# A change to a kernel

A Trainium2 kernel in raw Bass. Each change is traced through the code before it is run; then its result is given, and at the end why.

## The inputs

From the reference program:

~~~python
D_MODEL = 1024
BATCH = 1
SEQ = 128
DEPTH = 2
DEC_BATCH = 1
DEC_SEQ = 512
PAST_LEN = 128
GRID_W = 64
N_EVEN = (DEPTH + 1) // 2
N_ODD = DEPTH // 2
EPS = 1e-6
Q_BLOCK = 128
ROPE_BASE = 10000.0
B_HEADS = 8
B_KV_HEADS = 2
B_HEAD_DIM = 64
A_HEADS = 4
A_QK_DIM = 64
A_V_DIM = 128
A_CHUNK = 64
EVEN_IN = B_HEADS * B_HEAD_DIM + 2 * B_KV_HEADS * B_HEAD_DIM + A_HEADS * (2 * A_QK_DIM + 2 * A_V_DIM) + 4 * A_HEADS
EVEN_MIX = B_HEADS * B_HEAD_DIM + A_HEADS * A_V_DIM
C_HEADS = 8
C_Q_LORA = 384
C_KV_LORA = 256
C_NOPE = 64
C_ROPE = 32
C_V = 64
D_RNN = 512
RG_BLOCKS = 8
RG_BW = D_RNN // RG_BLOCKS
RG_C = 8.0
CONV_W = 4
CONV_LEFT = 2
ODD_IN = C_Q_LORA + C_KV_LORA + C_ROPE + 2 * D_RNN
ODD_MIX = C_HEADS * C_V + D_RNN
N_EXPERTS = 16
EXPERT_FF = 512
EC_CAPACITY = 2
kernel_name = 'hybrid_diffusion_prefix_step'
~~~

The reference program's inputs, by name, type and shape:

~~~text
x_prompt: float32 [1, 128, 1024]
x_sample: float32 [1, 512, 1024]
state_mlstm_C: float32 [1, 1, 2, 4, 64, 128]
state_mlstm_n: float32 [1, 1, 2, 4, 64]
state_mlstm_m: float32 [1, 1, 2, 4]
cache_gqa_k: float32 [1, 1, 128, 2, 64]
cache_gqa_v: float32 [1, 1, 128, 2, 64]
cache_mla_ckv: float32 [1, 1, 128, 256]
cache_mla_krope: float32 [1, 1, 128, 32]
state_rglru_h: float32 [1, 1, 2, 512]
c: float32 [1, 1024]
c_ctx: float32 [1024]
norm1_w: float32 [2, 1024]
norm2_w: float32 [2, 1024]
final_norm_w: float32 [1024]
ada_w: float32 [2, 1024, 6144]
ada_b: float32 [2, 6144]
ev_w_in: float32 [1, 1024, 2320]
ev_w_out: float32 [1, 1024, 1024]
gqa_q_norm: float32 [1, 64]
gqa_k_norm: float32 [1, 64]
mlstm_gate_b: float32 [1, 16]
mlstm_norm_w: float32 [1, 512]
od_w_in: float32 [1, 1024, 1696]
od_w_out: float32 [1, 1024, 1024]
mla_q_norm: float32 [1, 384]
mla_kv_norm: float32 [1, 256]
mla_w_uq: float32 [1, 384, 768]
mla_w_ukv: float32 [1, 256, 1024]
rg_conv_w: float32 [1, 4, 512]
rg_conv_b: float32 [1, 512]
rg_wa: float32 [1, 2, 8, 64, 64]
rg_ba: float32 [1, 2, 512]
rg_wx: float32 [1, 2, 8, 64, 64]
rg_bx: float32 [1, 2, 512]
rg_lambda: float32 [1, 2, 512]
router_w: float32 [2, 1024, 16]
exp_w_gate: float32 [2, 16, 1024, 512]
exp_w_up: float32 [2, 16, 1024, 512]
exp_w_down: float32 [2, 16, 512, 1024]
~~~

## The kernel

This version passes the check below. Parts that the changes do not touch are left out, as marked.

~~~python
import itertools
import math
from contextlib import ExitStack
import concourse.bass as bass
from concourse import mybir
F32 = mybir.dt.float32
F32R = mybir.dt.float32r
U32 = mybir.dt.uint32
I32 = mybir.dt.int32
BF16 = mybir.dt.bfloat16
ALU = mybir.AluOpType
ACT = mybir.ActivationFunctionType
AX = mybir.AxisListType
P = 128
D = 1024
KD = D // P
NS, NP = 512, 128
NT = NS + NP
TILES = NT // P
ST = NS // P
PT = ST
# ... lines 22 to 32 left out
CH, CQL, CKVL, CNOPE, CROPE, CV = 8, 384, 256, 64, 32, 64
CQK = CNOPE + CROPE
DR, RGB, RGW = 512, 8, 64
ODD_IN = CQL + CKVL + CROPE + 2 * DR
ODD_TOK = CQL + CKVL + CROPE
NE, FF = 16, 512
CAPS, CAPP = NS * 2 // NE, NP * 2 // NE
CAP = CAPS + CAPP
FB = FF // P
class Steps:
    def __init__(self, eng, sem):
        self.eng, self.sem, self.n = eng, sem, 0
    def __call__(self, ins):
        self.n += 1
        ins.then_inc(self.sem, 1)
        return self.n
    def wait(self):
        self.eng.wait_ge(self.sem, self.n)
    def link(self, ins):
        self(ins)
        self.wait()
# ... lines 54 to 68 left out
def build(nc, A, O):
    ctx = ExitStack()
    with ctx:
        place = {}
        def sb(name, shape, dt=F32):
            t = ctx.enter_context(nc.sbuf_tensor(name, shape, dt))
            place[name] = nc.sbuf_base - 4 * math.prod(shape[1:])
            return t
# ... lines 77 to 79 left out
        def sem(name):
            in_use.append(nc.alloc_semaphore(name))
            return in_use[-1]
# ... lines 83 to 86 left out
        def dram(name, shape):
            return nc.dram_tensor(name, shape, F32, kind="Internal").ap()
        x_rows = dram("x_rows", [NT, D])
        xm_rows = dram("xm_rows", [NT, D])
        mod_rows = dram("mod_rows", [2, 2, 6 * D])
        ring = sb("ring", [P, 6, 4096])
        xT = sb("xT", [P, KD, NT])
        xr = sb("xr", [P, TILES, D])
        proj = sb("proj", [P, TILES, PROJ_W])
        ident = sb("ident", [P, P])
        small = sb("small", [P, 640])
        hold = sb("hold", [P, 2, D])
        psum = ctx.enter_context(nc.psum_tensor("psum", [P, 8, 512], F32))
        def bank(n, w=512):
            return psum[:, n, 0:w]
# ... lines 102 to 113 left out
        xm = sb("xm", [P, 2, D])
# ... lines 115 to 172 left out
                    own = Steps(dve, s["own"])
# ... lines 174 to 176 left out
                    dve.sem_inc(s["rows"], 1)
# ... lines 178 to 204 left out
        XM = Carve(xm[:, :, :].rearrange("p a b -> p (a b)"))
        tabs, wqk, kc = XM(ST, 2, BD), XM(2, BD), XM(P)
# ... lines 207 to 215 left out
        ML_AT = R2.at
# ... lines 217 to 227 left out
        def values_of(t, lo=0, n=AH):
            return proj[:, t, C_VA + 129 * lo:C_VA + 129 * (lo + n)].rearrange("p (h e) -> p h e", e=AV + 1)
        def front(x_in, w_in):
# ... lines 231 to 241 left out
            UB = 4
            N = NCUT * TILES
# ... lines 244 to 436 left out
                    own = Steps(act, s["aown"])
# ... lines 438 to 514 left out
                    own = Steps(dve, s["own"])
# ... lines 516 to 532 left out
                            dve.tensor_tensor(low[:, k:k + 2, :], raw[:, k:k + 2, :], high[:, k:k + 2, :], ALU.subtract).then_inc(s["wlow"], 1)
# ... lines 534 to 547 left out
                            dve.tensor_scalar(proj[:, t, C_KA:C_KA + 256], src[:, 0:256], AQ ** -0.5, None, ALU.mult).then_inc(s["half"], 1)
# ... lines 549 to 583 left out
                            dve.sem_inc(s["S"], 1)
# ... lines 585 to 671 left out
                            dve.sem_inc(s["rows"], 1)
# ... lines 673 to 682 left out
                        pool.tensor_tensor(xm[:, t % 2, :], xm[:, t % 2, :], shift[t // ST], ALU.add).then_inc(s["xm"], 1)
# ... lines 684 to 700 left out
        def mlstm():
# ... lines 702 to 714 left out
            HA = proj[:, :, C_VA:C_VA + AH * AV]
            OA = proj[:, :, C_OA:C_OA + AH * AV]
# ... lines 717 to 726 left out
            with nc.Block("mlstm") as block:
# ... lines 728 to 860 left out
                def _(dve):
                    own = Steps(dve, s["own"])
# ... lines 863 to 913 left out
                        dve.tensor_reduce(ssq[:, 4 * t:4 * t + 4], sq.rearrange("p (h d) -> p h d", d=AV), AX.X, ALU.add).then_inc(s["ssq"], 1)
# ... lines 915 to 929 left out
                    for t in range(TILES):
                        dve.wait_ge(s["ow"], t + 1)
                        for h in range(AH):
                            sl = slice(h * AV, (h + 1) * AV)
                            ins = dve.scalar_tensor_tensor(out=HA[:, t, sl], in0=HA[:, t, sl], scalar=rs[:, 4 * t + h:4 * t + h + 1], in1=OA[:, t, sl],
# ... lines 935 to 947 left out
        def attention(name, heads, scale, q_of, k_of, v_of, slots, tmp, extra=None):
# ... lines 949 to 953 left out
            units = [(h, t) for h in range(heads) for t in range(TILES)]
            wide = [t < ST for _, t in units]
            N = len(units)
# ... lines 957 to 962 left out
            def rows(u):
# ... lines 964 to 972 left out
            with nc.Block(name) as block:
# ... lines 974 to 978 left out
                def _(pe):
                    def turn(u):
# ... lines 981 to 1025 left out
                    own = Steps(dve, s["own"])
# ... lines 1027 to 1094 left out
        gate = sb("gate", [CAP, NE])
# ... lines 1096 to 1098 left out
        def out_loads(l, w_out, s):
            def issue(sp):
                sp.dma_start(wv, w_out.rearrange("(k p) n -> p k n", p=P)).then_inc(s["w"], 16)
                for t in range(TILES):
                    if l:
                        src = x_rows[t * P:(t + 1) * P, :]
                    else:
                        src = A["x_sample"][0, t * P:(t + 1) * P, :] if t < ST else A["x_prompt"][0]
# ... lines 1107 to 1110 left out
        EXPERT_W = ("exp_w_gate", "exp_w_up", "exp_w_down")
        EXPERT_ORDER = [(0, 0), (1, 0)]
# ... lines 1113 to 1115 left out
        PLACE_OF = {w: m for m, w in enumerate(EXPERT_ORDER)}
        NSLOT, NHIGH, HW = 8, 6, 2048
        SLOT_AT = (4, 5, 2, 3, 0, 1, 6, 7)
# ... lines 1119 to 1121 left out
        wlow = [nc.alloc_sbuf_tensor_at(f"wlow{i}", [P, 4096], F32R, offset=place["ring"] + 4 * 4096 * SLOT_AT[i]) for i in range(NSLOT)]
        def load_weights(sp, l, m, ready):
            n, e = EXPERT_ORDER[m]
            src = A[EXPERT_W[n]][l, e].rearrange("(p k) n -> p (k n)", p=P)
# ... lines 1126 to 1128 left out
        def out_and_route(l, early, ready):
# ... lines 1130 to 1134 left out
            junk = cs(D)
            rw = cs(KD, NE)
            g = cs(512)
            g2 = cs(2, 512)
# ... lines 1139 to 1143 left out
            ssq, rstd, mxs, sums = small[:, 0:5], small[:, 8:13], small[:, 16:21], small[:, 24:29]
# ... lines 1145 to 1147 left out
            with nc.Block(f"out_{l}") as block:
# ... lines 1149 to 1171 left out
                def _(pe):
# ... lines 1173 to 1187 left out
                    def turn(t):
# ... lines 1189 to 1195 left out
                    def logits(t):
                        pe.wait_ge(s["copied"], 2 * t + 2)
                        dst = lg[0][:, t * NE:(t + 1) * NE] if t < ST else lg[1]
# ... lines 1199 to 1228 left out
                    own = Steps(dve, s["own"])
# ... lines 1230 to 1244 left out
                        dve.tensor_tensor(xm[:, t % 2, :], xm[:, t % 2, :], mods[:, t // ST, 0, :], ALU.add).then_inc(s["xm"], 1)
# ... lines 1246 to 1277 left out
                        dve.tensor_tensor(wv_low[:, 2 * q:2 * q + 2, :], wv[:, 2 * q:2 * q + 2, :], wv_high[:, 2 * q:2 * q + 2, :], ALU.subtract).then_inc(s["wlow"], 1)
# ... lines 1279 to 1313 left out
                def _(pool):
# ... lines 1315 to 1318 left out
                    for h in range(2):
                        half = slice(h * 512, (h + 1) * 512)
# ... lines 1321 to 1324 left out
                    pool.tensor_tensor(xm[:, PT % 2, :], xm[:, PT % 2, :], mods[:, 1, 0, :], ALU.add).then_inc(s["xm"], 1)
                @block.scalar
                def _(act):
                    def root(t):
# ... lines 1329 to 1357 left out
                    for h in range(2):
                        act.wait_ge(s["mm"], 2 * PT + h + 1)
                        act.activation(g2[:, h, :], bank((2 * PT + h) % 4), ACT.Copy).then_inc(s["pt"], 1)
                        if h == 0:
                            exponent(0)
                    root(PT)
                    turn_copy(PT)
# ... lines 1365 to 1371 stand in the diff
            xg = cs(2, D)
            hid = cs(FF)
            cr = Carve(proj_r, cs.at)
            xgT = cr(2, KD, CAP)
            high = [cr(HW) for _ in range(2)]
            high += [hold_r, xm_r, xr_r[:, TILES * D - HW:]]
            ye = modrow[:, :, :].rearrange("p a n -> p (a n)")
# ... lines 1379 to 1384 left out
            def low_of(m, h):
                return wlow[m % NSLOT][:, h * HW:(h + 1) * HW]
            with nc.Block(f"experts_{l}") as block:
                @block.sync
                def _(sp):
                    for m in range(6, NSLOT):
# ... lines 1391 to 1404 stand in the diff
                        if e >= 2:
                            pool.wait_ge(s["xT"], 2 * (e - 1))
# ... lines 1407 to 1417 stand in the diff
                    gather(1)
                    for e in range(NE):
                        if e + 2 < NE:
# ... lines 1421 to 1424 left out
                    pool.wait_ge(s["sc"], 16 * NE)
                @block.tensor
                def _(pe):
                    def turn(e):
# ... lines 1429 to 1476 left out
                    for e in range(NE):
# ... lines 1478 to 1481 left out
                        if e + 1 < NE:
                            turn(e + 1)
                        if e:
# ... lines 1485 to 1490 stand in the diff
                        act.wait_ge(ready[m % NSLOT], 16 * (m // NSLOT + 1))
                        for h in range(2):
                            if m >= 3:
                                act.wait_ge(s["mm"] if h else s["half"], m - 2)
                            act.activation(high_of(m, h), raw_of(m, h), ACT.Copy).then_inc(s["high"], 1)
                    def turn_high(e):
                        if e:
                            act.wait_ge(s["mm"], PLACE_OF[1, e - 1] + 1)
# ... lines 1499 to 1511 left out
                    def weigh(e):
                        act.wait_ge(s["mm"], PLACE_OF[2, e] + 1)
                        if e:
                            act.wait_ge(s["sc"], 16 * e)
                        for c in range(2):
                            act.activation(ye[0:CAP, c * 512:(c + 1) * 512], bank(4 + c)[0:CAP, :], ACT.Copy, scale=gate[:, e:e + 1]).then_inc(s["ys"], 1)
# ... lines 1518 to 1520 left out
                    for e in range(NE):
# ... lines 1522 to 1528 left out
                        if e + 1 < NE:
                            weights_high(PLACE_OF[0, e + 1])
                            turn_high(e + 1)
                            weights_high(PLACE_OF[1, e + 1])
# ... lines 1533 to 1539 stand in the diff
                        for h in range(2):
                            dve.wait_ge(s["high"], 2 * m + h + 1)
                            dve.tensor_tensor(low_of(m, h), raw_of(m, h), high_of(m, h), ALU.subtract).then_inc(s["low"], 1)
                    def turn_low(e):
                        for h in range(2):
                            dve.wait_ge(s["xH"], 2 * e + h + 1)
                            dve.tensor_tensor(xgT[:, 1, 4 * h:4 * h + 4, :], bank(h)[:, 0:4 * CAP].rearrange("p (k c) -> p k c", k=4),
                                              xgT[:, 0, 4 * h:4 * h + 4, :], ALU.subtract).then_inc(s["xL"], 1)
# ... lines 1548 to 1557 left out
                    for e in range(NE):
# ... lines 1559 to 1561 left out
                        if e + 1 < NE:
                            weights_low(PLACE_OF[0, e + 1])
                        hidden(e)
                        if e + 1 < NE:
                            turn_low(e + 1)
# ... lines 1567 to 1572 stand in the diff
        XS, XPR = 2, NS + 5
        CW, CP = XPR + NP - XS, XPR - XS
        xp = pc(4, XL)
        xg = pc(4, NT)
# ... lines 1577 to 1581 left out
        wuq = Carve(ringf)(3, CH * CQK)
# ... lines 1583 to 1594 left out
        MLA_TOP = 16896
        Qr = Carve(ringf, MLA_TOP)(TILES, CH * CQK)
        xrc = Carve(xr[:, :, :].rearrange("p a b -> p (a b)"))
# ... lines 1598 to 1634 stand in the diff
                return n + 1 - sum(by_dve[:n + 1])
            def dve_done(n):
                return sum(by_dve[:n + 1])
            def parcol(nm, i):
# ... lines 1639 to 1659 stand in the diff
            plan += [("qt", n) for n in range(2 * TILES)]
            def tc_done(i):
                return 2 + 3 * i
            with nc.Block("odd_front") as block:
                @block.sync
# ... lines 1665 to 1680 stand in the diff
                        for kind, nm in enumerate(("rg_wa", "rg_wx")):
                            for r in range(2):
                                b4 = rgbd.rearrange("p (d w f) n -> p d w f n", d=2, w=2)
                                sp.dma_start(b4[r * 64:r * 64 + 64, d, kind, :, r * 64:r * 64 + 64],
                                             A[nm][0, d].rearrange("(f r) a b -> r a f b", r=2)[r]).then_inc(s["rg"], 16)
# ... lines 1686 to 1700 left out
                    sp.dma_start(O[8][0, 0], po[:, PT, KR0:KR0 + CROPE]).then_inc(s["out"], 16)
# ... lines 1702 to 1705 left out
                    sp.wait_ge(s["out"], 16 * 2)
                    sp.wait_ge(s["outh"], 16 * 2)
# ... lines 1708 to 1719 stand in the diff
                        i = WOF[what]
                        w, w_low = odd_w[i][1:3]
                        if what[0] == "x":
                            lo, width = SPANS[span]
                            st, st_low = ([x[:, k, t * P:(t + 1) * P] for k in range(KD)] for x in (w, w_low))
                            mv, mv_low = [xTh[:, k, lo:lo + width] for k in range(KD)], [xTl[:, lo // P:(lo + width) // P, k, :] for k in range(KD)]
                            pe.wait_ge(s["xlow"], TILES if span else ST)
                        else:
# ... lines 1728 to 1739 stand in the diff
                        mm.then_inc(s["mm"], 1)
                    def gates_of(f):
                        if f == 0:
                            pe.wait_ge(s["rg"], 16 * 8)
                        pe.wait_ge(s["conv"], f + 1)
# ... lines 1745 to 1781 left out
                    def keys_values(n):
# ... lines 1783 to 1789 left out
                        for k in range(2):
                            if n < 8:
                                j, c = n // 2, n % 2
                                lo, w = (0, 512) if c == 0 else (512, 256)
# ... lines 1794 to 1797 left out
                    def turn_query(n):
# ... lines 1799 to 1802 left out
                            pe.wait_ge(s["qtc"], n - 3)
                        for h in range(4):
# ... lines 1805 to 1814 stand in the diff
                        elif what == "gate":
                            gates_of(n)
# ... lines 1817 to 1825 left out
                def _(act):
                    own = Steps(act, s["aown"])
                    def root(t):
                        act.wait_ge(x_in[t], 16)
# ... lines 1830 to 1844 stand in the diff
                        what, t, span = units[n]
                        if by_dve[n]:
                            return
# ... lines 1848 to 1854 stand in the diff
                            width = ODD_CUTS[2][1]
                            dst = po[:, t, 512:ODD_TOK]
                        else:
                            dst = xg[:, t, lo:lo + width]
                        act.activation(dst, bank(n % UB, width), ACT.Copy).then_inc(s["act"], 1)
                    def sigmoids(f):
                        for d in range(2):
                            for kind in range(2):
# ... lines 1863 to 1865 left out
                                dst = (Rt, It)[kind][2 * f + d]
                                bias = parcol(("rg_ba", "rg_bx")[kind], 4 * d + f)
# ... lines 1868 to 1877 left out
                    def keys_values(n):
                        act.wait_ge(s["kvmm"], n + 1)
                        b = n % 4
                        if n < 8:
                            j, c = n // 2, n % 2
                            lo, w = (0, 512) if c == 0 else (512, 256)
                            own(act.activation(kT2[0:64, 2 * j, lo:lo + w], psum[0:64, b, 0:w], ACT.Copy))
                            act.activation(kT2[0:64, 2 * j + 1, lo:lo + w], psum[64:128, b, 0:w], ACT.Copy).then_inc(s["mc"], 1)
                        else:
                            if n == 8:
# ... lines 1888 to 1911 stand in the diff
                            sc = sp_[:, 4 * d + f:4 * d + f + 1]
                            own.link(act.activation(th[n], Rt[n], ACT.Tanh, scale=sc))
                            act.activation(Rt[n], Rt[n], ACT.Exp, scale=sc).then_inc(s["ex"], 1)
                        elif what == "sq":
                            act.wait_ge(s["dve"], dve_done(N - 1))
                            act.wait_ge(s["act"], act_done(PO1_END - 1))
# ... lines 1918 to 1941 left out
                        elif what == "qt":
# ... lines 1943 to 1947 left out
                            act.activation(qT2[0:CQK, 4 * c:4 * c + 4, t * P:(t + 1) * P], psum[0:CQK, 4 + n % 4, :].rearrange("p (h c) -> p h c", h=4),
                                           ACT.Copy).then_inc(s["qtc"], 1)
                @block.vector
                def _(dve):
                    own = Steps(dve, s["own"])
                    def apply(t):
                        dve.wait_ge(s["turned"], t + 1)
# ... lines 1955 to 1989 stand in the diff
                        own.link(dve.tensor_scalar(xc[f], xp[:, f, 0:CW], parcol("rg_conv_w", f), parcol("rg_conv_b", f), ALU.mult, ALU.add))
                        for w in range(1, 4):
                            own.link(dve.scalar_tensor_tensor(out=xc[f], in0=xp[:, f, w:w + CW], scalar=parcol("rg_conv_w", 4 * w + f),
                                                              in1=xc[f], op0=ALU.mult, op1=ALU.add))
                        dve.sem_inc(s["conv"], 1)
                    def norms():
                        dve.wait_ge(s["tabs"], 16 * 4)
# ... lines 1997 to 2010 left out
                    def scan(n):
# ... lines 2012 to 2021 left out
                    def rotate(t):
# ... lines 2023 to 2030 left out
                                own(dve.tensor_tensor(quarters(b3, "h")[:, :, a, u, :], quarters(q3, "h")[:, :, a, 1 - u, :],
                                                      sn[:, a, u, :].unsqueeze(1).to_broadcast([P, CH, 8]), ALU.mult))
# ... lines 2033 to 2048 stand in the diff
                            conv(n)
                        elif what == "tanh":
# ... lines 2051 to 2054 left out
                            dve.scalar_tensor_tensor(out=th[n], in0=tq, scalar=1.0, in1=th[n], op0=ALU.add, op1=ALU.mult).then_inc(s["b"], 1)
# ... lines 2056 to 2083 left out
                        pool.tensor_tensor(xT[:, 4 + f, :], xg[:, f, :], th[2 * f], ALU.mult).then_inc(s["sum"], 1)
        def final_norm():
# ... lines 2086 to 2088 left out
            nw, junk = cs(D), cs(D)
            ssq, rstd = small[:, 0:TILES], small[:, 8:8 + TILES]
            with nc.Block("final_norm") as block:
                @block.sync
                def _(sp):
# ... lines 2094 to 2096 left out
                    for t in range(TILES):
                        sp.wait_ge(s["y"], t + 1)
                        dst = O[1][0, t * P:(t + 1) * P, :] if t < ST else O[0][0]
# ... lines 2100 to 2110 left out
                    own = Steps(dve, s["own"])
# ... lines 2112 to 2129 left out
        def even_values(h, t, j):
# ... lines 2131 to 2133 left out
            return proj[:, (j - 1) if t < ST else PT, C_VB + g * 64:C_VB + g * 64 + 64]
        early = {n: sem("e0_" + n) for n in ("w", "gm", "x")}
        tmp = Carve(ringf, ML_AT)
        slots = [proj[:, :, 0:512], proj[:, :, C_QA:C_QA + 512], tmp(TILES, NS), tmp(TILES, NS)]
        attention("gqa", BH, BD ** -0.5, lambda h, t: qT[64 * (h // 4):64 * (h // 4) + 64, h % 4, t * P:(t + 1) * P],
# ... lines 2139 to 2145 stand in the diff
        early = {n: sem("e1_" + n) for n in ("w", "gm", "x")}
        tmp = Carve(ringf, MLA_TOP)
        slots = SLOT_C + [tmp(TILES, NS), tmp(TILES, NS)]
        attention("mla", CH, CQK ** -0.5, lambda h, t: qT2[0:CQK, h, t * P:(t + 1) * P],
                  lambda h, t: kT2[0:CQK, h, 0:NT] if t < ST else kT2[0:CQK, h, NT:NT + P],
# ... lines 2151 to 2157 stand in the diff
    def rope(half):
        inv = (np.float32(10000.0) ** (-np.arange(half, dtype=np.float32) / np.float32(half))).astype(np.float32)
        t = np.arange(NS)
# ... lines 2161 to 2186 left out
def kernel(**inputs):
# ... lines 2188 to 2191 left out
    arrays, A = {}, {}
    for name, a in [*inputs.items(), *tables().items()]:
        a = np.ascontiguousarray(a)
        arrays[f"in_{name}_dram"] = a
        A[name] = nc.dram_tensor(f"in_{name}_dram", a.shape, mybir.dt.from_np(a.dtype), kind="ExternalInput").ap()
    O = [nc.dram_tensor(f"out_{i}_dram", shape, F32, kind="ExternalOutput").ap() for i, shape in enumerate(OUTS)]
# ... lines 2198 to 2200 left out
~~~

## The check

Each version is built for the chip and then run in the instruction-level simulator with its race detector on. The run must end, and the outputs must be finite and agree with the reference within bounds. A version can fail by a data race, a semaphore race, a deadlock, NaN or inf, wrong values, a read of memory that it has not written, or a refusal by the build. The simulator fills memory that was never written with NaN and refuses most reads of bytes that still belong to an earlier tile.

## Change 1, to the kernel above

~~~diff
--- before.py
+++ after.py
@@ -1365,7 +1365,7 @@
                     exponent(1)
         def experts(l, ready, following):
             s = {n: sem(f"x{l}_{n}") for n in ("g2", "gat0", "gat1", "xT", "xH", "xL", "hs", "hid", "hT", "hH", "hL",
-                                              "ys", "ye", "sc", "high", "low", "half", "mm", "next")}
+                                              "ys", "ye", "sc", "high", "low", "half", "mm", "last")}
             M = len(EXPERT_ORDER)
             cs = Carve(projf)
             g2 = cs(D)
@@ -1391,14 +1391,13 @@
                         load_weights(sp, l, m, ready)
                     for cond, lo, hi in ((0, 0, CAPS), (1, CAPS, CAP)):
                         sp.dma_start(g2[lo:hi, :], mod_rows[l, cond:cond + 1, 5 * D:6 * D].to_broadcast([hi - lo, D])).then_inc(s["g2"], 16)
+                    if following:
+                        following["sync_first"](sp)
                     for m in range(NSLOT, M):
                         sp.wait_ge(s["mm"], m - NSLOT + 1)
                         load_weights(sp, l, m, ready)
-                    for (dst, src), used in zip(following, (M - NSLOT + 1, M - NSLOT + 2, M - NSLOT + 5)):
-                        sp.wait_ge(s["mm"], used)
-                        sp.dma_start(dst, src).then_inc(s["next"], 16)
                     if following:
-                        sp.wait_ge(s["next"], 16 * len(following))
+                        following["sync_last"](sp, s["mm"])
                 @block.gpsimd
                 def _(pool):
                     def gather(e):
@@ -1407,11 +1406,14 @@
                         pool.indirect_dma_start(xg[0:CAP, e % 2, :], None, xm_rows,
                                                 bass.IndirectOffsetOnAxis(ap=idx[:, e:e + 1], axis=0)).then_inc(s[f"gat{e % 2}"], 16)
                     def scatter(e):
-                        pool.wait_ge(s["ys"], 2 * (e + 1))
                         if e == 0:
                             pool.wait_ge(s["g2"], 32)
-                        pool.tensor_tensor(ye[0:CAP, :], ye[0:CAP, :], g2[0:CAP, :], ALU.mult).then_inc(s["ye"], 1)
-                        pool.wait_ge(s["ye"], e + 1)
+                        if e < NE - 1:
+                            pool.wait_ge(s["ys"], 2 * (e + 1))
+                            pool.tensor_tensor(ye[0:CAP, :], ye[0:CAP, :], g2[0:CAP, :], ALU.mult).then_inc(s["ye"], 1)
+                        else:
+                            pool.wait_ge(s["last"], 2)
+                        pool.wait_ge(s["ye"], min(e + 1, NE - 1))
                         pool.indirect_dma_start(x_rows, bass.IndirectOffsetOnAxis(ap=idx[:, e:e + 1], axis=0), ye[0:CAP, :], None,
                                                 compute_op=ALU.add).then_inc(s["sc"], 16)
                     gather(0)
@@ -1485,6 +1487,8 @@
                             down(e - 1)
                     turn_hidden(NE - 1)
                     down(NE - 1)
+                    if following:
+                        following["tensor_last"](pe)
                 @block.scalar
                 def _(act):
                     def weights_high(m):
@@ -1533,7 +1537,8 @@
                     weights_high(PLACE_OF[2, NE - 1])
                     weigh(NE - 2)
                     hidden_high(NE - 1)
-                    weigh(NE - 1)
+                    if following:
+                        following["scalar_last"](act, s["mm"])
                 @block.vector
                 def _(dve):
                     def weights_low(m):
@@ -1567,6 +1572,17 @@
                             weights_low(PLACE_OF[1, e + 1])
                     weights_low(PLACE_OF[2, NE - 1])
                     hidden_low(NE - 1)
+                    if following:
+                        following["vector_before"](dve)
+                    dve.wait_ge(s["mm"], PLACE_OF[2, NE - 1] + 1)
+                    dve.wait_ge(s["g2"], 32)
+                    dve.wait_ge(s["sc"], 16 * (NE - 1))
+                    for c in range(2):
+                        part = slice(c * 512, (c + 1) * 512)
+                        dve.scalar_tensor_tensor(out=ye[0:CAP, part], in0=bank(4 + c)[0:CAP, :], scalar=gate[:, NE - 1:NE], in1=g2[0:CAP, part],
+                                                 op0=ALU.mult, op1=ALU.mult).then_inc(s["last"], 1)
+                    if following:
+                        following["vector_last"](dve)
         pc = Carve(projf)
         po = pc(TILES, ODD_TOK)
         XL = NT + 6
@@ -1598,37 +1614,96 @@
         cqT, ckvT = xrc(3, NT), xrc(2, NT + P)
         xtc = Carve(xT[:, 0:4, :].rearrange("p a b -> p (a b)"))
         ra, rb = xtc(ST, CH * CROPE), xtc(ST, CH * CROPE)
+        ROWS = [("rg_conv_w", 16), ("rg_conv_b", 4), ("rg_ba", 8), ("rg_bx", 8), ("rg_lambda", 8), ("state_rglru_h", 8)]
+        NROW = 5 * KD + sum(c for _, c in ROWS)
+        row_at = dict(zip([nm for nm, _ in ROWS], itertools.accumulate([5 * KD] + [c for _, c in ROWS])))
+        keep = sb("keep", [P, 272])
+        prow, par, sp_ = keep[0:NROW, 0:128], keep[:, 128:128 + NROW], keep[:, 224:232]
+        e_, z_, z2, p_ = (keep[:, 232 + 8 * i:240 + 8 * i] for i in range(4))
         ODD_CUTS = [(ODD_TOK, 512, 4 * 4096, 2 * 4096), (0, 512, 5 * 4096, 3 * 4096), (512, ODD_TOK - 512, 0, 1280), (ODD_TOK + 512, 512, 4 * 4096, 3 * 4096)]
         def odd_weight(i):
             c, n, raw_at, high_at = ODD_CUTS[i]
             return cube(ringf, raw_at, n), cube(ring_r, high_at, n), cube(ring_r, raw_at, n), A["od_w_in"][0, :, c:c + n].rearrange("(k p) n -> p k n", p=P)
         odd_w = [odd_weight(i) for i in range(len(ODD_CUTS))]
+        def odd_ahead():
+            s = {n: sem("n1a_" + n) for n in ("rows", "turnrows", "par", "ab", "q", "own", "aown", "whigh", "w0", "w1", "w2")}
+            def sync_first(sp):
+                for cond in range(2):
+                    sp.dma_start(prow[2 * KD * cond:2 * KD * (cond + 1), :], mod_rows[1, cond, 0:2 * D].rearrange("(k p) -> k p", p=P)).then_inc(s["rows"], 16)
+                sp.dma_start(prow[4 * KD:5 * KD, :], A["norm1_w"][1].rearrange("(k p) -> k p", p=P)).then_inc(s["rows"], 16)
+                for nm, c in ROWS:
+                    a = A[nm]
+                    names = {3: "a b (f p) -> (a b f) p", 2: "a (f p) -> (a f) p", 4: "a b c (f p) -> (a b c f) p"}[len(a.shape)]
+                    sp.dma_start(prow[row_at[nm]:row_at[nm] + c, :], a.rearrange(names, p=P)).then_inc(s["rows"], 16)
+            def sync_last(sp, mm):
+                for i, used in enumerate((41, 42, 45)):
+                    sp.wait_ge(mm, used)
+                    sp.dma_start(odd_w[i][0], odd_w[i][3]).then_inc(s[f"w{i}"], 16)
+            def tensor_last(pe):
+                pe.wait_ge(s["rows"], 16 * 9)
+                pe.transpose(bank(7)[:, 0:NROW], prow, ident[0:NROW, 0:NROW]).then_inc(s["turnrows"], 1)
+            def scalar_last(act, mm):
+                own = Steps(act, s["aown"])
+                for i, free in enumerate((43, 44, 45)):
+                    act.wait_ge(s[f"w{i}"], 16)
+                    act.wait_ge(mm, free)
+                    for k in range(0, KD, 2):
+                        act.activation(odd_w[i][1][:, k:k + 2, :], odd_w[i][0][:, k:k + 2, :], ACT.Copy).then_inc(s["whigh"], 1)
+                act.wait_ge(s["par"], 1)
+                own.link(act.activation(e_, par[:, row_at["rg_lambda"]:row_at["rg_lambda"] + 8], ACT.Abs))
+                act.activation(e_, e_, ACT.Exp, scale=-1.0).then_inc(s["ab"], 1)
+            def low(dve, i):
+                raw, high, lo = odd_w[i][0:3]
+                for k in range(0, KD, 2):
+                    dve.wait_ge(s["whigh"], 4 * i + k // 2 + 1)
+                    dve.tensor_tensor(lo[:, k:k + 2, :], raw[:, k:k + 2, :], high[:, k:k + 2, :], ALU.subtract)
+            def vector_before(dve):
+                low(dve, 0)
+            def vector_last(dve):
+                low(dve, 1)
+                low(dve, 2)
+                own = Steps(dve, s["own"])
+                dve.wait_ge(s["turnrows"], 1)
+                dve.tensor_copy(par, bank(7)[:, 0:NROW]).then_inc(s["par"], 1)
+                dve.wait_ge(s["par"], 1)
+                for c in range(2):
+                    scale = par[:, 2 * KD * c + KD:2 * KD * (c + 1)]
+                    own(dve.scalar_tensor_tensor(out=scale, in0=scale, scalar=1.0, in1=par[:, 4 * KD:5 * KD], op0=ALU.add, op1=ALU.mult))
+                dve.wait_ge(s["ab"], 1)
+                own.link(dve.tensor_scalar(z_, e_, 2.0, None, ALU.add))
+                own.link(dve.reciprocal(z_, z_))
+                own.link(dve.tensor_tensor(z_, z_, e_, ALU.mult))
+                own.link(dve.tensor_tensor(z2, z_, z_, ALU.mult))
+                own.link(dve.tensor_scalar(p_, z2, 1.0 / 17, None, ALU.mult))
+                for k in range(15, 1, -2):
+                    own.link(dve.scalar_tensor_tensor(out=p_, in0=p_, scalar=1.0 / k, in1=z2, op0=ALU.add, op1=ALU.mult))
+                own.link(dve.scalar_tensor_tensor(out=p_, in0=p_, scalar=1.0, in1=z_, op0=ALU.add, op1=ALU.mult))
+                own.link(dve.tensor_scalar(z2, par[:, row_at["rg_lambda"]:row_at["rg_lambda"] + 8], -1.0, 0.0, ALU.mult, ALU.max))
+                own.link(dve.scalar_tensor_tensor(out=p_, in0=p_, scalar=2.0, in1=z2, op0=ALU.mult, op1=ALU.add))
+                dve.tensor_scalar(sp_, p_, -8.0, None, ALU.mult).then_inc(s["q"], 1)
+            return {"sync_first": sync_first, "sync_last": sync_last, "tensor_last": tensor_last, "scalar_last": scalar_last,
+                    "vector_before": vector_before, "vector_last": vector_last}
         def odd_front():
-            s = {n: sem("n1_" + n) for n in ("rows", "turnrows", "par", "ab", "q", "zero", "rg", "tabs", "wxg", "ck", "kvw", "wuq", "whigh", "wlow",
-                                             "ssq", "root", "recip", "xs", "turned", "tmp", "xhigh", "xlow", "mm", "act", "dve", "own", "aown",
+            s = {n: sem("n1_" + n) for n in ("zero", "rg", "tabs", "wxg", "ck", "kvw", "wuq", "whigh", "wlow", "diag", "tmpa",
+                                             "ssq", "root", "recip", "turned", "tmp", "xhigh", "xlow", "mm", "act", "dve", "own", "aown",
                                              "conv", "gmm", "sg", "y", "ex", "b", "sqrt", "h", "sum", "gelu", "fin", "cend",
                                              "sq", "root2", "norm", "t", "tc", "qmm", "qc", "q2", "kvmm", "mc", "qt", "qtc", "krd", "out", "outh")}
             x_in = [sem(f"n1_x{t}") for t in range(TILES)]
             ssq, rstd = small[:, 0:TILES], small[:, 8:8 + TILES]
             ssq2, rs2 = small[:, 16:26], small[:, 32:42]
-            par = small[:, 48:140]
-            sp_ = small[:, 144:152]
-            e_, z_, z2, p_ = (small[:, 152 + 8 * i:160 + 8 * i] for i in range(4))
             cend = small[:, 184:192]
-            ROWS = [("rg_conv_w", 16), ("rg_conv_b", 4), ("rg_ba", 8), ("rg_bx", 8), ("rg_lambda", 8), ("state_rglru_h", 8)]
-            NROW = 5 * KD + sum(c for _, c in ROWS)
-            row_at = dict(zip([nm for nm, _ in ROWS], itertools.accumulate([5 * KD] + [c for _, c in ROWS])))
-            prow = small[0:NROW, 192:320]
+            diag = small[:, 320:576].rearrange("p (a c) -> p a c", a=2)
             krot = small[:, 320:320 + 2 * ST * CROPE].rearrange("p (a t d) -> p a t d", a=2, t=ST)
             KR0 = CQL + CKVL
-            junk = psum[:, 2:4, :].rearrange("p a n -> p (a n)")
+            junk = xg.rearrange("p f n -> p (f n)")[:, 0:D]
             UB = 4
             SPANS = ((0, NS), (NS, NP))
-            units = [("xp", f, sp_n) for f, sp_n in ((0, 0), (1, 0), (0, 1), (1, 1), (2, 0), (2, 1), (3, 0), (3, 1))]
-            units += [("po0", t, 0) for t in range(TILES)] + [("po1", t, 0) for t in range(TILES)]
+            units = [("po0", t, 0) for t in range(ST)]
+            units += [("xp", f, sp_n) for f, sp_n in ((0, 0), (1, 0), (0, 1), (1, 1), (2, 0), (2, 1), (3, 0), (3, 1))]
+            units += [("po0", PT, 0)] + [("po1", t, 0) for t in range(TILES)]
             units += [("xg", f, sp_n) for f in range(4) for sp_n in range(2)]
             N = len(units)
-            XP_END, PO0_END, PO1_END = 8, 13, 18
+            XP_END, PO0_END, PO1_END = 12, 13, 18
             WOF = {"xp": 0, "po0": 1, "po1": 2, "xg": 3}
             by_dve = [1 if what == "po0" else 0 for what, _, _ in units]
             def act_done(n):
@@ -1639,21 +1714,20 @@
                 return par[:, row_at[nm] + i:row_at[nm] + i + 1]
             def quarters(x, lead):
                 return x.rearrange(f"p {lead} (a u i) -> p {lead} a u i", a=2, u=2)
-            plan = [("params", 0), ("split", 0), ("xs", 0), ("xs", 1), ("turn", 0), ("apply", 0)]
+            plan = [("xs", 0), ("xs", 1), ("turn", 0), ("apply", 0)]
             for t in range(1, TILES):
                 if t + 1 < TILES:
                     plan.append(("xs", t + 1))
-                plan += [("turn", t), ("apply", t)]
-            plan += [("split", 1), ("unit", 0), ("unit", 1), ("unit", 2), ("conv", 0), ("split", 2), ("unit", 3), ("conv", 1),
-                     ("unit", 4), ("unit", 5), ("conv", 2), ("unit", 6), ("unit", 7), ("conv", 3)]
-            for t in range(TILES):
-                plan.append(("unit", XP_END + t))
-                if t < 4:
-                    plan.append(("gate", t))
-            plan += [("split", 3), ("unit", 13), ("tanh", 0), ("unit", 14), ("tanh", 1), ("unit", 15), ("tanh", 2), ("unit", 16), ("tanh", 3),
-                     ("unit", 17), ("tanh", 4), ("sq", 0), ("tanh", 5), ("unit", 18), ("unit", 19), ("tanh", 6), ("tanh", 7), ("root2", 0),
-                     ("scan", 0), ("scan", 1), ("unit", 20), ("unit", 21), ("scan", 2), ("scan", 3), ("unit", 22), ("unit", 23), ("scan", 4), ("scan", 5),
-                     ("unit", 24), ("unit", 25), ("scan", 6), ("scan", 7),
+                plan += [("turn", t), ("unit", t - 1), ("apply", t)]
+                if t > 1:
+                    plan.append(("evict", t - 2))
+            plan += [("evict", 3), ("unit", 4), ("unit", 5), ("evict", 4), ("unit", 6), ("evict", 5), ("evict", 6), ("conv", 0), ("unit", 7), ("evict", 7), ("conv", 1),
+                     ("unit", 8), ("evict", 8), ("unit", 9), ("evict", 9), ("conv", 2), ("unit", 10), ("evict", 10), ("unit", 11), ("evict", 11), ("conv", 3),
+                     ("unit", 12), ("evict", 12), ("gate", 0), ("unit", 13), ("evict", 13), ("gate", 1), ("unit", 14), ("evict", 14), ("gate", 2), ("split", 3),
+                     ("unit", 15), ("evict", 15), ("gate", 3), ("unit", 16), ("evict", 16), ("unit", 17), ("evict", 17), ("tanh", 0), ("tanh", 1), ("unit", 18),
+                     ("tanh", 2), ("tanh", 3), ("evict", 18), ("unit", 19), ("evict", 19), ("tanh", 4), ("sq", 0), ("unit", 20), ("evict", 20), ("tanh", 5), ("unit", 21), ("evict", 21),
+                     ("tanh", 6), ("tanh", 7), ("root2", 0), ("scan", 0), ("scan", 1), ("unit", 22), ("evict", 22), ("unit", 23), ("evict", 23),
+                     ("scan", 2), ("scan", 3), ("scan", 4), ("scan", 5), ("unit", 24), ("evict", 24), ("unit", 25), ("evict", 25), ("scan", 6), ("scan", 7),
                      ("pt", 0), ("pt", 1), ("pt", 2), ("uq", 0), ("uq", 1), ("pt", 3), ("uq", 2), ("uq", 3), ("gelu", 0), ("pt", 4), ("uq", 4), ("uq", 5), ("pt", 5)]
             plan += [("uq", n) for n in range(6, 2 * TILES)]
             plan += [("kv", n) for n in range(8 + TILES + 1)]
@@ -1665,16 +1739,7 @@
                 def _(sp):
                     def row(t):
                         sp.dma_start(xr[:, t, :], x_rows[t * P:(t + 1) * P, :]).then_inc(x_in[t], 16)
-                    row(0)
-                    for cond in range(2):
-                        sp.dma_start(prow[2 * KD * cond:2 * KD * (cond + 1), :], mod_rows[1, cond, 0:2 * D].rearrange("(k p) -> k p", p=P)).then_inc(s["rows"], 16)
-                    row(1)
-                    sp.dma_start(prow[4 * KD:5 * KD, :], A["norm1_w"][1].rearrange("(k p) -> k p", p=P)).then_inc(s["rows"], 16)
-                    for nm, c in ROWS:
-                        a = A[nm]
-                        names = {3: "a b (f p) -> (a b f) p", 2: "a (f p) -> (a f) p", 4: "a b c (f p) -> (a b c f) p"}[len(a.shape)]
-                        sp.dma_start(prow[row_at[nm]:row_at[nm] + c, :], a.rearrange(names, p=P)).then_inc(s["rows"], 16)
-                    for t in range(2, TILES):
+                    for t in range(TILES):
                         row(t)
                     sp.wait_ge(s["zero"], 1)
                     for d in range(2):
@@ -1708,12 +1773,12 @@
                 @block.tensor
                 def _(pe):
                     def turn(n):
-                        pe.wait_ge(s["xs"], n + 1)
+                        pe.wait_ge(s["diag"], n + 1)
                         if n >= 2:
                             pe.wait_ge(s["tmp"], n - 1)
-                        for h in range(2):
-                            for k in range(4):
-                                mm = pe.transpose(bank(4 + 2 * (n % 2) + h)[:, k * P:(k + 1) * P], xr[:, n, (4 * h + k) * P:(4 * h + k + 1) * P], ident[:, :])
+                            pe.wait_ge(s["tmpa"], n - 1)
+                        for k in range(KD):
+                            mm = pe.matmul(bank(4 + 2 * (n % 2) + k // 4)[:, (k % 4) * P:(k % 4 + 1) * P], xr[:, n, k * P:(k + 1) * P], diag[:, n % 2, :], start=True, stop=True)
                         mm.then_inc(s["turned"], 1)
                     def unit(n):
                         what, t, span = units[n]
@@ -1728,12 +1793,13 @@
                             width = ODD_CUTS[i][1]
                             st, st_low = [xTh[:, k, t * P:(t + 1) * P] for k in range(KD)], [xTl[:, t, k, :] for k in range(KD)]
                             mv, mv_low = ([x[:, k, :] for k in range(KD)] for x in (w, w_low))
+                            pe.wait_ge(s["xlow"], t + 1)
                         if n >= UB:
                             pe.wait_ge(s["act"], act_done(n - UB))
                             pe.wait_ge(s["dve"], dve_done(n - UB))
                         for k in range(KD):
-                            if k % 2 == 0:
-                                pe.wait_ge(s["wlow"], 4 * i + k // 2 + 1)
+                            if i == 3 and k % 2 == 0:
+                                pe.wait_ge(s["wlow"], k // 2 + 1)
                             pe.matmul(bank(n % UB, width), st[k], mv[k], start=(k == 0), stop=False)
                             pe.matmul(bank(n % UB, width), st[k], mv_low[k], start=False, stop=False)
                             mm = pe.matmul(bank(n % UB, width), st_low[k], mv[k], start=False, stop=(k == KD - 1))
@@ -1805,10 +1871,7 @@
                             mm = pe.transpose(psum[0:CQK, 4 + n % 4, h * P:(h + 1) * P], Qr[:, t, (4 * c + h) * CQK:(4 * c + h + 1) * CQK], ident[:, :])
                         mm.then_inc(s["qt"], 1)
                     for what, n in plan:
-                        if what == "params":
-                            pe.wait_ge(s["rows"], 16 * 9)
-                            pe.transpose(bank(0)[:, 0:NROW], prow, ident[0:NROW, 0:NROW]).then_inc(s["turnrows"], 1)
-                        elif what == "turn":
+                        if what == "turn":
                             turn(n)
                         elif what == "unit":
                             unit(n)
@@ -1830,15 +1893,10 @@
                         act.activation(junk, xr[:, t, :], ACT.Square, accum_out=ssq[:, t:t + 1]).then_inc(s["ssq"], 1)
                         act.wait_ge(s["ssq"], t + 1)
                         act.activation(rstd[:, t:t + 1], ssq[:, t:t + 1], ACT.Sqrt, scale=1.0 / D, bias=EPS).then_inc(s["root"], 1)
-                        act.wait_ge(s["recip"], t + 1)
-                        act.activation(xr[:, t, :], xr[:, t, :], ACT.Copy, scale=rstd[:, t:t + 1]).then_inc(s["xs"], 1)
                     def weights_high(i):
                         raw, high = odd_w[i][0:2]
-                        if i == 2:
-                            act.wait_ge(s["rows"], 16 * 9)
-                        elif i == 3:
-                            act.wait_ge(s["wxg"], 16)
-                            act.wait_ge(s["mm"], PO0_END)
+                        act.wait_ge(s["wxg"], 16)
+                        act.wait_ge(s["mm"], PO0_END)
                         for k in range(0, KD, 2):
                             act.activation(high[:, k:k + 2, :], raw[:, k:k + 2, :], ACT.Copy).then_inc(s["whigh"], 1)
                     def evict(n):
@@ -1848,7 +1906,7 @@
                         act.wait_ge(s["mm"], n + 1)
                         lo, width = SPANS[span]
                         if what == "xp":
-                            if n == 0:
+                            if n == 4:
                                 act.wait_ge(s["zero"], 4)
                             dst = xp[:, t, XPR:XPR + width] if span else xp[:, t, XS:XS + width]
                         elif what == "po1":
@@ -1888,24 +1946,28 @@
                                 act.wait_ge(s["h"], 16)
                             act.activation(v2[n - 8], bank(b), ACT.Copy).then_inc(s["mc"], 1)
                     for what, n in plan:
-                        if what == "params":
-                            act.wait_ge(s["par"], 1)
-                            own.link(act.activation(e_, par[:, row_at["rg_lambda"]:row_at["rg_lambda"] + 8], ACT.Abs))
-                            act.activation(e_, e_, ACT.Exp, scale=-1.0).then_inc(s["ab"], 1)
-                        elif what == "split":
+                        if what == "split":
                             weights_high(n)
                         elif what == "xs":
                             root(n)
                         elif what == "apply":
+                            act.wait_ge(s["turned"], n + 1)
+                            if n >= 2:
+                                act.wait_ge(s["xlow"], n - 1)
+                            c = 2 * KD * (n // ST)
+                            for k in range(4, KD):
+                                ins = act.activation(xm[:, n % 2, k * P:(k + 1) * P], bank(5 + 2 * (n % 2))[:, (k - 4) * P:(k - 3) * P], ACT.Identity,
+                                                     scale=par[:, c + KD + k:c + KD + k + 1], bias=par[:, c + k:c + k + 1])
+                            ins.then_inc(s["tmpa"], 1)
                             act.wait_ge(s["tmp"], n + 1)
+                            act.wait_ge(s["tmpa"], n + 1)
                             act.activation(xTh[:, :, n * P:(n + 1) * P], xm[:, n % 2, :].rearrange("p (k c) -> p k c", k=KD), ACT.Copy).then_inc(s["xhigh"], 1)
-                        elif what == "unit":
+                        elif what == "evict":
                             evict(n)
                         elif what == "gate":
                             sigmoids(n)
                         elif what == "tanh":
                             if n == 0:
-                                act.wait_ge(s["q"], 1)
                                 act.wait_ge(s["sg"], 16)
                                 own.wait()
                             d, f = n % 2, n // 2
@@ -1955,35 +2017,16 @@
                         if t >= 2:
                             dve.wait_ge(s["xlow"], t - 1)
                         c = 2 * KD * (t // ST)
-                        for k in range(KD):
-                            ins = dve.tensor_scalar(xm[:, t % 2, k * P:(k + 1) * P], bank(4 + 2 * (t % 2) + k // 4)[:, (k % 4) * P:(k % 4 + 1) * P],
+                        for k in range(4):
+                            ins = dve.tensor_scalar(xm[:, t % 2, k * P:(k + 1) * P], bank(4 + 2 * (t % 2))[:, k * P:(k + 1) * P],
                                                     par[:, c + KD + k:c + KD + k + 1], par[:, c + k:c + k + 1], ALU.mult, ALU.add)
                         ins.then_inc(s["tmp"], 1)
                         dve.wait_ge(s["xhigh"], t + 1)
                         dve.tensor_tensor(xTl[:, t], xm[:, t % 2, :].rearrange("p (k c) -> p k c", k=KD), xTh[:, :, t * P:(t + 1) * P], ALU.subtract).then_inc(s["xlow"], 1)
-                    def params():
-                        dve.wait_ge(s["turnrows"], 1)
-                        dve.tensor_copy(par, bank(0)[:, 0:NROW]).then_inc(s["par"], 1)
-                        dve.wait_ge(s["par"], 1)
-                        for c in range(2):
-                            scale = par[:, 2 * KD * c + KD:2 * KD * (c + 1)]
-                            own(dve.scalar_tensor_tensor(out=scale, in0=scale, scalar=1.0, in1=par[:, 4 * KD:5 * KD], op0=ALU.add, op1=ALU.mult))
-                        dve.wait_ge(s["ab"], 1)
-                        own.link(dve.tensor_scalar(z_, e_, 2.0, None, ALU.add))
-                        own.link(dve.reciprocal(z_, z_))
-                        own.link(dve.tensor_tensor(z_, z_, e_, ALU.mult))
-                        own.link(dve.tensor_tensor(z2, z_, z_, ALU.mult))
-                        own.link(dve.tensor_scalar(p_, z2, 1.0 / 17, None, ALU.mult))
-                        for k in range(15, 1, -2):
-                            own.link(dve.scalar_tensor_tensor(out=p_, in0=p_, scalar=1.0 / k, in1=z2, op0=ALU.add, op1=ALU.mult))
-                        own.link(dve.scalar_tensor_tensor(out=p_, in0=p_, scalar=1.0, in1=z_, op0=ALU.add, op1=ALU.mult))
-                        own.link(dve.tensor_scalar(z2, par[:, row_at["rg_lambda"]:row_at["rg_lambda"] + 8], -1.0, 0.0, ALU.mult, ALU.max))
-                        own.link(dve.scalar_tensor_tensor(out=p_, in0=p_, scalar=2.0, in1=z2, op0=ALU.mult, op1=ALU.add))
-                        dve.tensor_scalar(sp_, p_, -8.0, None, ALU.mult).then_inc(s["q"], 1)
                     def weights_low(i):
                         raw, high, low = odd_w[i][0:3]
                         for k in range(0, KD, 2):
-                            dve.wait_ge(s["whigh"], 4 * i + k // 2 + 1)
+                            dve.wait_ge(s["whigh"], k // 2 + 1)
                             dve.tensor_tensor(low[:, k:k + 2, :], raw[:, k:k + 2, :], high[:, k:k + 2, :], ALU.subtract).then_inc(s["wlow"], 1)
                     def conv(f):
                         dve.wait_ge(s["act"], (3, 4, 6, 8)[f])
@@ -2033,16 +2076,18 @@
                         own.wait()
                         dve.tensor_tensor(q3, a3, b3, ALU.add).then_inc(s["q2"], 1)
                     for what, n in plan:
-                        if what == "params":
-                            params()
-                        elif what == "split":
+                        if what == "split":
                             weights_low(n)
                         elif what == "xs":
                             dve.wait_ge(s["root"], n + 1)
                             dve.reciprocal(rstd[:, n:n + 1], rstd[:, n:n + 1]).then_inc(s["recip"], 1)
+                            if n >= 2:
+                                dve.wait_ge(s["turned"], n - 1)
+                            dve.wait_ge(s["recip"], n + 1)
+                            dve.tensor_scalar(diag[:, n % 2, :], ident[:, :], rstd[:, n:n + 1], None, ALU.mult).then_inc(s["diag"], 1)
                         elif what == "apply":
                             apply(n)
-                        elif what == "unit" and by_dve[n]:
+                        elif what == "evict" and by_dve[n]:
                             dve.wait_ge(s["mm"], n + 1)
                             dve.tensor_copy(po[:, units[n][1], 0:512], bank(n % UB)).then_inc(s["dve"], 1)
                         elif what == "conv":
@@ -2139,7 +2184,7 @@
                   even_keys, even_values, slots, tmp, extra={"sync": out_loads(0, A["ev_w_out"][0], early)})
         ready = expert_semaphores(0)
         out_and_route(0, early, ready)
-        experts(0, ready, [(odd_w[i][0], odd_w[i][3]) for i in range(3)])
+        experts(0, ready, odd_ahead())
         clear_semaphores()
         odd_front()
         clear_semaphores()
@@ -2151,7 +2196,7 @@
                   lambda h, t, j: v2[j if t < ST else TILES][:, h * CV:(h + 1) * CV], slots, tmp, extra={"sync": out_loads(1, A["od_w_out"][0], early)})
         ready = expert_semaphores(1)
         out_and_route(1, early, ready)
-        experts(1, ready, [])
+        experts(1, ready, None)
         final_norm()
 def tables():
     import numpy as np
~~~

### Trace

1. Hunks in order.
   - `experts` semaphores: `next` becomes `last`.
   - Sync: `sync_first` comes before the m≥8 loads, and `sync_last` replaces the prefetch.
   - Pool `scatter`: e=15 skips its multiply.
   - PE: `tensor_last` (bank 7). ACT: `weigh(15)` gives way to `scalar_last`. DVE: `vector_before`, two fused writes of `ye` from banks 4 and 5, then `vector_last`.
   - New tile `keep` [128,272] holds `prow`, `par`, `sp_` and four temporaries. `odd_ahead` adds 11 semaphores.
   - `odd_front`: `diag` in `small[320:576]`, `junk` moved to `xg`, units reordered, `XP_END` 8→12, new plan with `evict`, row loads simplified.
   - PE `turn` becomes a matmul with `diag`. `wlow` is waited on only for i=3. `apply` is split between ACT and DVE. `params` is removed.
   - Calls: `odd_ahead()` and `None`.

2. `keep` layout. NROW = 40 + 16+4+8+8+8+8 = 92. `par` takes 128..220, `sp_` 224..232, and the temporaries 232..264, inside 272. The tile adds 1088 bytes per partition. `PROJ_W` and some allocations are left out, so no total can be formed.

3. Parameter rows. `sync_first` issues 2+1+6 = 9 DMAs, and PE waits `rows` for 144. Rows 0..91 are all written before the transpose, whose output is [128,92] with `ident[0:92,0:92]`. Is bank 7 still being read? The transpose follows `down(NE - 1)`. That step consumes the last hidden split, so the evictions feeding it are finished. Only banks 4 and 5 remain to be read. Exact bank use inside the hidden steps is left out.

4. Ring slots. `SLOT_AT` maps slots 0..4 to parts 4,5,2,3,0.
   - The last users with M=48 are m=40 (part 4), 41 (part 5), 42 (part 2), 43 (part 3) and 44 (part 0).
   - Raw loads wait for mm 41, 42 and 45, into parts 4, 5 and 0.
   - High copies wait for mm 43, 44 and 45, into parts 2, 3 and 0 (1280..2560). Each wait equals the last use plus one.
   - `low` overwrites raw only after `whigh` reaches `4*i+k//2+1`, so ACT has finished that pair.

5. Could these waits form a cycle? ACT reaches `scalar_last` after `hidden_high(NE - 1)`, and DVE reaches `vector_before` after `hidden_low(NE - 1)`. PE therefore has everything it needs for mm=48 from work already issued. Sync waits only on mm, and ACT's high copies on w0..w2 and mm. ACT's `par` wait needs DVE's `vector_last`, whose `low(1)` and `low(2)` need `whigh` up to 12. ACT gives those before its `par` wait. DVE's `ab` wait follows its `par` increment. No cycle.

6. Last expert. `ys` totals 30 from `weigh(0..14)`. A last `down` that needs banks 4 and 5 evicted can ask for at most 30. DVE waits mm≥48, g2≥32 and sc≥240 before writing `ye`, so scatter 14 has read it. Pool waits last≥2 and ye≥15, and the multiply of e=14 supplied the 15th. The accumulate DMAs stay serial: the Trainium skill, on DMA, requires the earlier DMA's semaphore, and DVE's sc≥240 carries that to Pool through `last`. Operands are one PSUM and one SBUF tensor plus a [80,1] scalar, legal for VectorE.

7. Parameter arithmetic. ACT's `Abs` and `Exp` on `e_` are linked. DVE changes only the scale columns while ACT reads the lambda columns, so they are disjoint. Every step of the chain but the last is linked, and the first `own.link` also covers the two scale writes. `sp_` and `par` are read in the next block, after `clear_semaphores()`. The `low` writes carry no increment, but later DVE instructions do, and ACT/DVE queues are strict FIFO. They are consumed only after the block ends; what the block's exit emits is not printed.

8. Transposing matmul. `xr[:, n, block]` as stationary and `diag` as moving give xrᵀ·diag: entry (d, token) equals x times rstd. That matches the former scaled transpose. Each 128-column piece has `start=True`. The skill's PSUM page says this clears bits and not data, and nothing accumulates across pieces, so they are safe in one bank.

9. `diag` reuse. For n=2, DVE waits turned≥1, when turn 0 has read slot 0. For n=4 it waits turned≥3. A self-wait on `recip` covers the stale-scalar hazard. `krot` shares `small[320:576]`. DVE passes turned≥5 in `apply(4)` before any later rotation work, though the writer of `krot` is left out.

10. Split `apply`. DVE reads bank 4 or 6 and writes xm columns 0..511. ACT reads bank 5 or 7 and writes 512..1023, so no bank is shared.
    - ACT then waits tmp≥n+1 and tmpa≥n+1, copies to `xTh` and raises xhigh. DVE waits xhigh≥n+1, which implies ACT's half has landed.
    - Reuse of `xm` at n=2 waits xlow≥1 on both engines. PE's turn 2 waits tmp≥1 and tmpa≥1, covering both banks' readers.

11. Front order. PE runs turn0, turn1, unit0, turn2, unit1, turn3, unit2, turn4, unit3, unit4.
    - Unit 0 waits xlow≥1, from `apply(0)` on DVE, which needs from PE only turned≥1. Turn 4 waits diag≥5, which DVE issues before `apply(3)`; its turned≥3 precedes turn 4 on PE.
    - Unit 4 waits dve_done(0)=1, and DVE evicts unit 0 after `apply(2)`. Unit 6 waits dve≥3 and xlow≥5; eviction 2 follows `apply(4)`. Unit 7 waits dve≥4.
    - All are reachable.

12. Middle and end.
    - The xp units are 4..11 and bump `act` to 1..8, with po0 not counting. `conv` waits (3,4,6,8) match f0, f1, f2, f3 in the order f0s0, f1s0, f0s1, f1s1, f2s0, f2s1, f3s0, f3s1.
    - The wait on `zero` moves to n==4, the first xp unit. Unit 16 needs dve_done(12)=5, given by evict 12 after conv 3.
    - `XP_END`=12 and `PO0_END`=13 are the true ends; act_done(17)=13 is reached by evict 17, before `sq`.
    - For N=26 every unit has one evict entry, 25 included.

13. Split 3. High goes to part 3, which holds po0's high half, after mm≥13, when unit 12 has finished. Raw goes to part 4 by a load whose wait is left out. DVE waits whigh 1..4 and PE wlow 1..4, both starting at zero in this block. PE has no need of split 3 before unit 18, so no cycle.

14. `junk` in `xg`. Is live data overwritten? Successive `root` writes are separated by ACT's own `ssq` wait, and the real `xg` writes begin at evict 18 on the same engine. po, xp and xg are consecutive carves, so the xp padding writes miss it. The place of `rgbd` is left out; an overlap cannot be shown.

15. Removed names. Printed waits on `rows`, `par`, `ab`, `q` and `xs` are gone from `odd_front`; `tanh` keeps sg≥16. Tanh, sq and scan entries moved later relative to the units, so waits in front of their buffers only become easier to meet. The semaphore total cannot be formed.

16. No fault follows from the printed lines. The riskiest new access is `scalar_last` writing high halves over live expert slots, closed by `act.wait_ge(mm, free)` with 43, 44, 45. Next is the shared `xm` in `apply`, closed by the tmp, tmpa, xhigh and xlow waits. What remains is unseen placement and the space total. The forecast is a pass.

Verdict before the run: it passes the check (chance of passing: 77 in 100).

### Result

The version passed the check. It also gave the right result on a Trainium2 chip.

## Why change 1 passed

A near version failed with a data race:

~~~text
PsumBankConflict: PSUM bank conflict (core 0): PE WRITE(psum) and the earlier Activation WRITE(psum) both use PSUM bank 2, partitions 0-31, and nothing orders them: the earlier instruction is Activation instruction #511 and engine PE is only synchronized with Activation instructions through #510.
Prior Instruction I-8433 : ACT Activation wait:S[n1_x4]>=16 out=[dt.float32@psum_set+1024:[[4096, 128], [1, 1024]], dt.float32@small_set+4:[[640, 128], [1, 1]]] in=[dt.float32@xr_set+4096:[[5120, 128], [1, 1024]], 0, 1, 0] func=ActivationFunctionType.Square  update:S[n1_ssq]++1
[cut]
~~~

From that version to this one:

~~~diff
--- before.py
+++ after.py
@@ -1696,5 +1696,5 @@
             krot = small[:, 320:320 + 2 * ST * CROPE].rearrange("p (a t d) -> p a t d", a=2, t=ST)
             KR0 = CQL + CKVL
-            junk = psum[:, 2:4, :].rearrange("p a n -> p (a n)")
+            junk = xg.rearrange("p f n -> p (f n)")[:, 0:D]
             UB = 4
             SPANS = ((0, NS), (NS, NP))
~~~

The easiest place to break was the scratch output of `root`. `act.activation(junk, xr[:, t, :], ACT.Square, ...)` used to write `psum[:, 2:4, :]`, before any unit ran. The new plan puts `("unit", t - 1)` among the `xs` and `turn` entries. Unit 2 therefore writes `bank(n % UB)`, bank 2, around the time of `root(4)`.

With n below `UB`, unit 2 has no wait on an evicted bank. Its `pe.wait_ge(s["xlow"], t + 1)`, here 3, reaches back through DVE to ACT's `xhigh` copy of `apply(2)`. `root(4)` comes next on ACT, so nothing orders it with PE.

The near version's message shows this: a Square waiting `S[n1_x4]>=16`, output at `psum_set+1024` over 1024 elements (banks 2 and 3), against a PE write in bank 2. PE is synchronized through #510 and the Square is #511. The message does not name the PE instruction; likely it is unit 2.

`junk = xg.rearrange("p f n -> p (f n)")[:, 0:D]` moves the scratch into SBUF. ACT writes it alone, and the first printed real write of `xg` is the later evict 18 on that engine. The rule comes from the message: two engines on one PSUM bank and partitions need an order. The Trainium skill's PSUM page states the same hazard by bank and quadrant.

The trace in hindsight. The forecast was right. Step 14 decided it only partly: it cleared the new scratch in `xg`, but never asked why banks 2 and 3 stopped being safe, and step 16 ranked other accesses as riskiest.

Step 15 is false in "Tanh, sq and scan entries moved later relative to the units": scans 4 and 5 still follow unit 23, and scans 6 and 7 still follow unit 25.

Steps 2, 3, 6, 7, 9, 13 and 14 rested in part on left-out lines: space, hidden-step banks, the wait in `down`, the block's exit, the writer of `krot`, the wait before the `wxg` load, the place of `rgbd`. The pass settles these for the check, and the chip's right result agrees.

To carry over. When a plan is reordered so that matmul units start among earlier stages, list every PSUM scratch output of other engines, discarded ones included, and check that each unit's bank has a wait reaching the last such write, above all for the first units that skip the eviction wait.
